# A change to a kernel

A Trainium2 kernel in raw Bass. Each change is traced through the code before it is run; then its result is given, and at the end why.

## The inputs

From the reference program:

~~~python
D_MODEL = 1024
BATCH = 1
SEQ = 512
DEPTH = 2
ATT_HEADS = 8
ATT_HEAD_DIM = 64
ATT_WIDTH = ATT_HEADS * ATT_HEAD_DIM
DILATED_PATTERNS = ((128, 1), (512, 4), (2048, 16))
ATT_BLOCK = 128
ROPE_THETA = 500000.0
ROPE_DIM = ATT_HEAD_DIM // 4
MLSTM_HEADS = 4
MLSTM_HEAD_DIM = 128
MLSTM_WIDTH = MLSTM_HEADS * MLSTM_HEAD_DIM
MLSTM_CHUNK = 64
CONV_WIDTH = 4
FORGET_BIAS = 3.0
D_FF = 4 * D_MODEL
NORM_EPS = 1e-6
COL_AQ = 0
COL_AK = COL_AQ + ATT_WIDTH
COL_AV = COL_AK + ATT_WIDTH
COL_MQ = COL_AV + ATT_WIDTH
COL_MK = COL_MQ + MLSTM_WIDTH
COL_MV = COL_MK + MLSTM_WIDTH
COL_MO = COL_MV + MLSTM_WIDTH
COL_MI = COL_MO + MLSTM_WIDTH
COL_MF = COL_MI + MLSTM_HEADS
COL_GA = COL_MF + MLSTM_HEADS
COL_GB = COL_GA + D_MODEL
D_IN = COL_GB + D_MODEL
DEPTH_2 = 1
SSD_HEADS = 16
SSD_HEAD_DIM = 64
SSD_INNER = SSD_HEADS * SSD_HEAD_DIM
SSD_GROUPS = 2
SSD_STATE = 128
SSD_CONV_DIM = SSD_INNER + 2 * SSD_GROUPS * SSD_STATE
SSD_CHUNK = 128
ATT_KV_HEADS = 2
IDX_HEADS = 4
def setup_inputs(seed=0):
    out = dict(first_inputs(seed))
    for name, value in second_inputs(seed + 1).items():
        if name != "x":
            out[name + "_2"] = value
    return out
def setup_inputs(seed=0):
    import zlib
    import numpy as np
    out = dict(_drawn_inputs(seed))
    spreads = {}
    factors = {'conv_b': 3.061}
    for name, (base, spread) in spreads.items():
        noise = np.random.default_rng([zlib.crc32(name.encode()), seed]).standard_normal(out[name].shape)
        drawn = base * np.exp(spread * noise) if base else spread * noise
        out[name] = jnp.asarray(drawn.astype(out[name].dtype))
    for name, factor in factors.items():
        out[name] = (out[name] * factor).astype(out[name].dtype)
    return out
~~~

## The kernel

This version passes the check below. Parts that the changes do not touch are left out, as marked.

~~~python
import math
from contextlib import ExitStack
import numpy as np
import concourse.bass as bass
from concourse import mybir
F32 = mybir.dt.float32
F32R = mybir.dt.float32r
I32 = mybir.dt.int32
ACT = mybir.ActivationFunctionType
ALU = mybir.AluOpType
AX = mybir.AxisListType
P = 128
T = 512
TT = T // P
D = 1024
KD = D // P
DEPTH = 2
EPS = 1e-6
BIG = 1e30
SLOT = 2048
UC = SLOT // KD
UT = UC // P
HEADS, HD = 8, 64
MH, MD = 4, 128
CONV = 4
DFF = 4 * D
AQ, AK, AV, MQ, MK, MV, MO = (512 * i for i in range(7))
MI = 3584
GA = MI + 2 * MH
GB = GA + D
# ... lines 31 to 33 left out
SH, SHD, SG = 16, 64, 2
# ... lines 35 to 42 left out
IH = 4
# ... lines 44 to 50 left out
C_ROT, C_QK, C_ST, C_KEEP, C_PAT = (P + 8 + P * i for i in range(5))
# ... lines 52 to 62 left out
    half = ROPE_DIM // 2
# ... lines 64 to 85 left out
    side, begin, budget = None, 0, 0
    def __init__(self, k, name, prev):
        self.k, self.name, self.prev, self.ends = k, name, prev, []
        self.base = dict(k.tallies.get(name, {}))
    def beside(self, side, begin, budget):
        self.side, self.begin, self.budget = side, begin, budget
        return begin + budget
    def share(self, n, steps):
        return self.begin + self.budget * n // steps
    def side_pe(self, pe, n, steps):
        if self.side:
            self.side.emit_pe(pe, self.share(n + 1, steps))
    def side_out(self, who, eng, n, steps):
        if self.side:
            self.side.emit_out(who, eng, self.share(n, steps))
# ... lines 101 to 105 left out
    def at(self, name, n):
        return self.sem(name), n + self.base.get(name, 0)
    def tally(self):
        return {}
    def settle(self):
        total = self.k.tallies.setdefault(self.name, {})
        for name, n in self.tally().items():
            total[name] = total.get(name, 0) + n
# ... lines 114 to 122 left out
    def __init__(self, nc, ctx):
        self.nc, self.ctx, self.named, self.tallies, self.tiles = nc, ctx, {}, {}, {}
        self.top = (nc.sbuf_base + 31) // 32 * 32
    def new_sem(self, name):
        return self.ctx.enter_context(self.nc.semaphore(name))
    def at(self, name, off, cols, dt=F32, parts=P):
# ... lines 129 to 135 left out
    def keep(self, name, cols, dt=F32):
# ... lines 137 to 143 left out
    def col(self, c):
        return self.pall[:, c:c + 1]
    def pick(self, h, n):
        return self.cst[0:n, C_ID + h:C_ID + h + 1].broadcast_to([n, P])
# ... lines 148 to 169 left out
    dst = k.wraw[:, slot * SLOT:slot * SLOT + n * cols].rearrange("p (k n) -> p k n", n=cols)
# ... lines 171 to 189 left out
def fm_unit(k, pe, u0, kt, cols, xh, xl, outs, ready=None, done=None, between=None):
# ... lines 191 to 232 left out
class Hand(Stage):
    ACC, SUMS, RSTD = 5, 6, 7
    def __init__(self, k, prev, tile, w, at, rstd, seed=KD - 1):
        super().__init__(k, "hand", prev)
        self.tile, self.w, self.rstd, self.seed = tile, w, rstd, seed
# ... lines 238 to 242 left out
        self.ends = [self.at("rstd", 1), self.at("recip", 1)]
# ... lines 244 to 250 left out
        act.activation(self.k.hh(t), self.x(t), ACT.Copy, scale=self.w(t)).then_inc(self.sem("hi"), 1)
# ... lines 252 to 260 left out
        t, ps = self.order[n], self.k.ps[:, self.ACC, :]
# ... lines 262 to 288 left out
          .then_inc(self.sem("spread"), 1)
    def act(self, act):
# ... lines 291 to 295 left out
        act.activation(k.root[:, 0:TT], k.ps[:, self.SUMS, 0:TT], ACT.Sqrt, bias=k.eps[:, 0:1],
                       scale=1.0 / D).then_inc(self.sem("root"), 1)
        act.wait_ge(*self.at("recip", 1))
        self.diagonals(act, self.diag, k.rtok, "diag")
        act.wait_ge(*self.at("spread", 1))
        act.activation(self.rstd, k.ps[:, self.RSTD, :], ACT.Copy).then_inc(self.sem("rstd"), 1)
# ... lines 302 to 309 left out
class TwoNorms(Hand):
    FIRST, ACC2 = 5, 4
    def __init__(self, k, prev, tile, w, w1, w1sq, at, rstd):
        super().__init__(k, prev, tile, w, at, rstd)
        self.w1, self.w1sq = w1, w1sq
        self.acc2, self.diag2 = self.sq[self.order[0]], self.sq[self.order[2]]
        self.r1, self.r2 = k.stat[:, 0:TT], k.stat[:, TT:2 * TT]
        self.m2, self.root2 = k.stat[:, 2 * TT:3 * TT], k.stat[:, 3 * TT:4 * TT]
# ... lines 318 to 320 left out
        t, ps = self.order[n], self.k.ps[:, self.ACC2, :]
# ... lines 322 to 346 left out
    def act(self, act):
# ... lines 348 to 352 left out
        act.activation(k.root[:, 0:TT], k.ps[:, self.SUMS, 0:TT], ACT.Sqrt, bias=k.eps[:, 0:1],
                       scale=1.0 / D).then_inc(self.sem("root"), 1)
        act.wait_ge(*self.at("first", 3))
        act.activation(self.root2, self.m2, ACT.Sqrt, bias=k.eps[:, 0:1], scale=1.0 / D)\
# ... lines 357 to 360 left out
        act.wait_ge(*self.at("spread", 1))
        act.activation(self.rstd, k.ps[:, self.RSTD, :], ACT.Copy).then_inc(self.sem("rstd"), 1)
# ... lines 363 to 375 left out
    def __init__(self, k, hand):
        super().__init__(k, "first_norm", [])
        self.hand = hand
        self.ends = [hand.at("normed", KD)]
# ... lines 380 to 386 left out
class LastNorm(Hand):
    SUMS, SLOTS = 7, 3
    def __init__(self, k, prev, tile, w, at):
        super(Hand, self).__init__(k, "hand", prev)
        self.tile, self.w = tile, w
        self.sq = [k.at(f"last_square{t}", at + t * T, T)[:, :] for t in range(self.SLOTS)]
        self.acc = k.at("last_sum", at + self.SLOTS * T, T)[:, :]
        self.ends = [self.at("recip", 1)]
    def tile_act(self, act, t):
# ... lines 396 to 400 left out
        act.activation(self.x(t), self.x(t), ACT.Copy, scale=self.w(t)).then_inc(self.sem("hi"), 1)
# ... lines 402 to 406 left out
    def add(self, dve, t):
        dve.wait_ge(*self.at("squared", t + 1))
        if t > 1:
            dve.wait_ge(*self.at("added", t - 1))
        dve.tensor_tensor(self.acc, self.acc, self.sq[(t - 1) % self.SLOTS], ALU.add).then_inc(self.sem("added"), 1)
    def act(self, act):
# ... lines 413 to 415 left out
        act.activation(k.root[:, 0:TT], k.ps[:, self.SUMS, 0:TT], ACT.Sqrt, bias=k.eps[:, 0:1],
                       scale=1.0 / D).then_inc(self.sem("root"), 1)
class Job:
    def __init__(self, who, evac, c=None, tm=None, need=(), rows=P, post=None):
        self.who, self.evac, self.c, self.tm, self.need, self.rows, self.post = who, evac, c, tm, need, rows, post
class Jobs(Stage):
# ... lines 422 to 424 left out
        self.units, self.jobs, self.pieces = [], [], []
# ... lines 426 to 428 left out
        self.hand, self.before, self.hooks = hand, before, {}
# ... lines 430 to 463 left out
    def ends_at(self, upto=None):
        n = sum(1 for job in self.jobs if upto is None or job.end <= upto)
        ends = [self.at(f"bank{b}", (n + 3 - b) // 4) for b in range(min(4, n))]
        return ends + [self.posted(self.jobs[n - 1])] if self.jobs[n - 1].posts else ends
    def read(self, job):
        return self.at(f"bank{job.n % 4}", job.n // 4 + 1)
    def posted(self, job):
        return self.at("post", job.posts)
    def sp(self, sp):
        for u, src, cols in self.units:
# ... lines 474 to 484 left out
    def lead_pe(self, pe, jobs):
        k = self.k
        wait_split(k, pe, jobs[0].u)
# ... lines 488 to 490 left out
        fm_lead(k, pe, jobs[0].u, jobs[0].kt, jobs[0].cols, self.hand, [k.ps[:, job.n, :] for job in jobs],
                [k.unit_used if job.last else self.sem("job") for job in jobs])
# ... lines 493 to 503 left out
    def step_pe(self, pe, job, t, i):
        k = self.k
        b, a = job.n % 4, k.slot(job.u) * SLOT + i * job.cols
        t0 = 0 if t is None else job.tm[0]
        if i == 0 and t in (None, t0):
            wait_split(k, pe, job.u)
            if job.n >= 4:
                pe.wait_ge(*self.at(f"bank{b}", job.n // 4))
# ... lines 512 to 519 left out
        else:
            _, t1, off, width, pitch = job.tm
# ... lines 522 to 532 left out
    def emit_out(self, who, eng, upto):
        while self.pos[who] < len(self.jobs) and self.jobs[self.pos[who]].end <= upto:
# ... lines 535 to 537 left out
            if job.who == who:
                self.done(eng, job)
                job.evac(eng, job.n % 4).then_inc(self.sem(f"bank{job.n % 4}"), 1)
            if who == "act":
                if job.last and not job.lead and job.u + 2 < self.k.units:
                    hi_unit(self.k, eng, job.u + 2, 0)
                if job.post:
# ... lines 545 to 554 stand in the diff
        self.jobs.emit_out("act", act, self.upto)
    def dve(self, dve):
        self.jobs.emit_out("dve", dve, self.upto)
class Rope(Stage):
    def __init__(self, k, name, prev, qk, t1, t2):
        super().__init__(k, name, prev)
        self.qk, self.t1, self.t2 = qk, t1, t2
        self.ends = [self.at("turned", 8)]
# ... lines 563 to 573 left out
    def dve(self, dve):
        k = self.k
        self.join(dve)
        for t in range(8):
            self.side_out("dve", dve, t, 8)
            scale = -HD ** -0.5 if t < 4 else 1.0
# ... lines 580 to 591 left out
class Attention(Stage):
    def __init__(self, k, name, prev, q, kk, v, mask, scr, ns, yhi, ylo, bias=None):
        super().__init__(k, name, prev)
        self.q, self.kk, self.v, self.mask, self.yhi, self.ylo, self.bias = q, kk, v, mask, yhi, ylo, bias
# ... lines 596 to 601 left out
        self.ends = [self.at("lo", self.pairs)]
        self.steps = 3 * (self.N + 3)
    PROBS, TURNED, ROW = TT * (TT + 1) // 2 * P, 13 * P, 3 * P
# ... lines 605 to 685 left out
    def act(self, act):
        k = self.k
        self.join(act)
        for n in range(self.N + 3):
# ... lines 690 to 707 left out
            if 0 <= m < self.N:
                p, i = divmod(m, TT)
                for j in range(2):
# ... lines 711 to 714 left out
                    dst = self.pt[:, a:a + (i + 1) * self.ROW].rearrange("p (b q) -> p b q", q=self.ROW)
                    act.activation(dst[:, :, 0:P],
# ... lines 717 to 725 stand in the diff
    def tap(self, t, j):
        a = t * (T + CONV - 1) + j
        return self.src[:, a:a + T]
    def act(self, act):
        k = self.k
        self.join(act)
# ... lines 732 to 737 stand in the diff
        for t in range(self.tiles):
            self.side_out("act", act, t + self.tiles, 2 * self.tiles)
            act.wait_ge(*self.at("taps", t + 1))
            d = self.dst[:, t * T:(t + 1) * T]
            act.activation(d, d, ACT.Silu).then_inc(self.sem("silu"), 1)
    def dve(self, dve):
        k = self.k
        self.join(dve)
        for t0 in range(0, self.tiles, 4):
            for j in range(1, CONV):
                self.side_out("dve", dve, t0 // 4 * 3 + j - 1, self.tiles // 4 * 3)
                for t in range(t0, t0 + 4):
                    d = self.dst[:, t * T:(t + 1) * T]
                    if j == 1:
                        dve.wait_ge(*self.at("tap", t + 1))
                    else:
                        dve.wait_ge(*self.at("part", t0 // 4 * 8 + (j - 2) * 4 + t - t0 + 1))
                    ins = dve.scalar_tensor_tensor(d, self.tap(t, j), k.col(self.wcol + j * self.tiles + t),
                                                   d, ALU.mult, ALU.add)
                    ins.then_inc(self.sem("taps" if j == CONV - 1 else "part"), 1)
    def pe(self, pe):
        self.side_pe(pe, 0, 1)
class Softplus(Stage):
    def __init__(self, k, name, prev, tmp, out, w, pre):
        super().__init__(k, name, prev)
        self.tmp, self.out, self.w, self.pre = tmp, out, w, pre
        self.ends = [self.at("step", 11)]
# ... lines 765 to 779 left out
        step = self.sem("step")
# ... lines 781 to 804 left out
    def __init__(self, k, name, prev, rows, p0, n, out):
        super().__init__(k, name, prev)
        self.rows, self.p0, self.n, self.out = rows, p0, n, out
        self.ends = [self.at("cols", 1)]
# ... lines 809 to 820 left out
        self.out(dve, self.k.ps[:, 7, 0:TT * self.n]).then_inc(self.sem("cols"), 1)
class Gates(Stage):
    def __init__(self, k, name, prev, sp, g8):
        super().__init__(k, name, prev)
        self.spf, self.g8 = sp, g8
        self.ends = [self.at("emt", 1)]
    def tally(self):
        return {"rows": 1, "scan": 6, "cols": 1, "acol": 1, "emt": 1}
    def pe(self, pe):
        k = self.k
        self.join(pe)
        for t in range(TT):
# ... lines 833 to 839 stand in the diff
                         k.const(C_ID)[0:MH, 0:MH])
# ... lines 841 to 851 stand in the diff
        dve.tensor_copy(m, k.ps[0:MH, 4, :]).then_inc(s, 1)
        dve.wait_ge(*self.at("scan", 1))
# ... lines 854 to 859 left out
        dve.tensor_tensor(ig, b, m, ALU.add).then_inc(s, 1)
        dve.wait_ge(*self.at("scan", 5))
        dve.tensor_scalar(b, ig, -1.0, 80.0, ALU.mult, ALU.min).then_inc(s, 1)
# ... lines 863 to 865 left out
    def act(self, act):
        k = self.k
        self.side_out("act", act, 1, 2)
        act.wait_ge(*self.at("cols", 1))
        act.wait_ge(*self.at("acol", 1))
        act.activation(k.acol[:, 16:32], k.ps[:, 7, 0:16], ACT.Exp).then_inc(self.sem("emt"), 1)
# ... lines 872 to 877 stand in the diff
        self.mo_ready = mo_ready
        self.e = k.at(f"{name}_decay", scr, 2 * T)
        self.sq = k.at(f"{name}_squares", scr, T)
        self.pt = k.at(f"{name}_weighted", scr + 2 * T, self.H_AT - 2 * T)
        self.hn = k.at(f"{name}_h", scr + self.H_AT, MH * T)
# ... lines 883 to 889 stand in the diff
                "stat": 5 * MH + 1, "out_gate": 1, "root": 1, "normed": 1}
    def num(self):
# ... lines 892 to 895 left out
    def pe(self, pe):
        k = self.k
# ... lines 898 to 905 stand in the diff
            for s in range(TT):
# ... lines 907 to 938 left out
    def dve(self, dve):
        k = self.k
        self.join(dve)
        st = k.stat
        step = self.sem("stat")
# ... lines 944 to 954 left out
        def weigh(h, s):
# ... lines 956 to 960 left out
            dve.scalar_tensor_tensor(self.weights(s, s * P, T), k.ps[:, 4 + n % 2, s * P:T],
                                     MD ** -0.5, self.e[:, n % 2 * T + s * P:(n % 2 + 1) * T],
# ... lines 963 to 978 stand in the diff
            den4 = den.rearrange("p (b t) -> p b t", b=2)
# ... lines 980 to 996 left out
            dve.wait_ge(*self.at("stat", ns))
# ... lines 998 to 1004 stand in the diff
           .then_inc(self.sem("out_gate"), 1)
        dve.wait_ge(*self.at("root", 1))
        dve.reciprocal(st[:, 48:64], st[:, 32:48]).then_inc(step, 1)
        dve.wait_ge(*self.at("stat", ns + 1))
        hn = self.hn[:, :].rearrange("p (g d) -> p g d", d=MD)
        dve.tensor_tensor(hn, hn, st[:, 48:64].unsqueeze(2).broadcast_to([P, 16, MD]), ALU.mult)\
# ... lines 1011 to 1017 stand in the diff
            dve.scalar_tensor_tensor(y, k.ps[:, 4 + h % 2, :], k.col(self.ncol + h),
                                     self.mo[:, h * T:(h + 1) * T], ALU.mult, ALU.mult)\
# ... lines 1020 to 1025 left out
    def act(self, act):
        k = self.k
        self.join(act)
        for h in range(MH):
            act.wait_ge(*self.at("spread", h + 1))
            act.activation(self.mb[:, h * T:(h + 1) * T], k.ps[:, 4 + h, :], ACT.Copy)\
# ... lines 1032 to 1047 stand in the diff
class Branches(Jobs):
    def __init__(self, k, name, hand, before, g, merged):
        super().__init__(k, name, [hand], hand, before)
        self.g, self.merged, self.gated, self.rstd = g, merged, 0, hand.rstd
        self.users = [None] * 4
        self.final = {}
    def tally(self):
        return {**super().tally(), "gated": self.gated}
    def gate(self, wgate, half, bias=None, free=()):
        k = self.k
        self.gates = []
        for j in range(2):
            jobs = []
            for t in range(2 * j, 2 * j + 2):
                waits = [self.read(self.users[t])] if self.users[t] else list(free)
                g = self.g[:, t * T:(t + 1) * T]
                def evac(dve, bank, g=g, waits=waits):
                    for s, v in waits:
                        dve.wait_ge(s, v)
                    return dve.tensor_tensor(g, k.ps[:, bank, :], self.rstd, ALU.mult)
                def post(act, g=g, t=t):
# ... lines 1069 to 1074 left out
    def up(self, wup, kt, y, half, add, need=(), free=()):
# ... lines 1076 to 1078 left out
        for j in range(nup):
            jobs = []
            for c in range(w // P):
                t = j * (w // P) + c
                waits = [self.posted(self.gates[t])] + (list(free) if t == 0 else [])
                if add:
                    self.gated += 1
                def evac(dve, bank, t=t, n=self.gated, waits=waits):
                    g = self.g[:, t * T:(t + 1) * T]
                    m = self.merged[:, (4 * half + t) * T:(4 * half + t + 1) * T]
                    for s, v in waits:
# ... lines 1090 to 1101 left out
    def __init__(self, k, name, prev, x, hi, lo, upto, tile, part=None):
        super().__init__(k, name, prev)
        self.x, self.hi, self.lo, self.upto, self.tile = x, hi, lo, upto, tile
        self.t0 = part.upto if part else 0
        if part:
            self.base = part.base
        self.ends = [self.at("lo", upto)]
# ... lines 1109 to 1125 left out
    def __init__(self, k, name, prev, w, x, xh, xl, read):
        super().__init__(k, name, prev)
        self.read = read
        self.w, self.x, self.xh, self.xl = w, x, xh, xl
        self.u0 = units(k, 4)
        self.ends = [self.at("added", 8)]
# ... lines 1132 to 1178 left out
class Up(Stage):
    def __init__(self, k, prev, hand, lead, free, src, n, fhi, flo, scr):
        super().__init__(k, "up", prev)
        self.rstd, self.lead, self.free = hand.rstd, hand if lead else None, free
        self.src, self.n, self.fhi, self.flo = src, n, fhi, flo
# ... lines 1184 to 1186 left out
        self.ends = [self.at("lo", n), self.at("hi", n)]
# ... lines 1188 to 1194 left out
    def pe(self, pe):
        k = self.k
        def unit(j, du):
# ... lines 1198 to 1200 left out
            if first:
                pe.wait_ge(*self.free(j))
# ... lines 1203 to 1209 left out
            fm_unit(k, pe, self.u0 + j, KD, UC, k.hh, k.hl, outs, between=between).then_inc(k.unit_used, 1)
# ... lines 1211 to 1240 left out
        rstd = self.rstd.unsqueeze(1).broadcast_to([P, UT, T])
# ... lines 1242 to 1258 left out
class Glu(Stage):
    def __init__(self, k, name, hand, free, src, n, fhi, flo, scr):
        super().__init__(k, name, [hand])
        self.lead, self.rstd, self.free = hand, hand.rstd, free
        self.src, self.n, self.fhi, self.flo = src, n, fhi, flo
        self.r, self.f = scr[0][:, :], scr[1][:, :]
        self.u0 = units(k, 2 * n)
        self.ends = [self.at("lo", n), self.at("hi", n)]
# ... lines 1267 to 1275 left out
    def pe(self, pe):
        k = self.k
        def pair(i):
            first = isinstance(i, int)
            for j in range(2):
                outs = [k.ps[:, 2 * j + c, :] for c in range(2)]
                wait_split(k, pe, self.u0 + j, i * 2)
                if first:
                    pe.wait_ge(*self.free(j))
# ... lines 1285 to 1290 left out
                fm_unit(k, pe, self.u0 + j, KD, UC, k.hh, k.hl, outs,
                        between=self.lead.spread if first else None).then_inc(k.unit_used, 1)
        self.pairs(pe, pair)
    def tiles(self, x, i):
        return x[:, bass.ds(i * (2 * T), 2 * T)]
# ... lines 1296 to 1309 left out
        rstd = self.rstd.unsqueeze(1).broadcast_to([P, UT, T])
# ... lines 1311 to 1331 left out
    def __init__(self, k, name, prev, up, src, n, fhi, flo):
        super().__init__(k, name, prev)
        self.up = up
        self.src, self.n, self.fhi, self.flo = src, n, fhi, flo
        self.u0 = units(k, n)
        self.ends = [self.at("added", 8)]
# ... lines 1338 to 1411 left out
    def __init__(self, k, name, sets, table, first, at):
        super().__init__(k, name, [])
        self.sets, self.table, self.first = sets, table, first
        self.prow = [k.at(f"{name}_rows{i}", at + i * P, P) for i in range(len(sets))]
        self.ends = [self.at("cols", 1 + len(sets) + 2 + DEPTH)]
# ... lines 1417 to 1432 left out
        dve.memset(k.eps[:, :], EPS).then_inc(self.sem("cols"), 1)
        dve.wait_ge(*self.at("turned", 1))
        for i, (_, dst) in enumerate(self.sets):
            dve.tensor_copy(dst, k.ps[:, 7, i * P:i * P + NPC]).then_inc(self.sem("cols"), 1)
# ... lines 1437 to 1439 left out
        dve.tensor_tensor(k.fw[:, 0:KD], first, second, ALU.mult).then_inc(self.sem("cols"), 1)
        dve.tensor_tensor(k.fw[:, KD:2 * KD], first, first, ALU.mult).then_inc(self.sem("cols"), 1)
# ... lines 1442 to 1444 left out
               .then_inc(self.sem("cols"), 1)
class Spread(Stage):
    def __init__(self, k, name, prev, bcasts):
        super().__init__(k, name, prev)
        self.bcasts = bcasts
        self.ends = [self.at("landed", 16 * len(bcasts))]
# ... lines 1451 to 1453 left out
        for dst, src in self.bcasts:
            act.dma_start(dst, src).then_inc(self.sem("landed"), 16)
class Fill(Stage):
    def __init__(self, k, name, prev, fills):
        super().__init__(k, name, prev)
        self.fills = fills
        self.ends = [self.at("filled", len(fills))]
# ... lines 1461 to 1467 left out
    def __init__(self, k, name, prev, x, table, params):
        super().__init__(k, name, prev)
        self.x, self.table, self.params = x, table, params
        self.xtm = k.at("setup_x", 0, TT * D)
        self.ends = [self.at("table", 16)]
# ... lines 1473 to 1516 left out
    def __init__(self, k, name, prev, positions, table, at):
        super().__init__(k, name, prev)
        self.positions, self.table = positions, table
        self.posi = k.at("setup_positions", at, T, I32)
        self.w = [k.at(f"setup_w{i}", at + (i + 1) * T, T) for i in range(4)]
        self.ends = [self.at("step", 16)]
# ... lines 1523 to 1527 left out
        step = self.sem("step")
# ... lines 1529 to 1541 left out
        for out, turn, shift in ((rs, 0.0, 0.0), (rc, 0.25, math.pi / 2)):
# ... lines 1543 to 1551 left out
    def __init__(self, k, name, prev, angles):
        super().__init__(k, name, prev)
        self.rs, self.rc = angles.w[2], angles.w[3]
# ... lines 1555 to 1565 left out
    def __init__(self, k, name, prev, c, xs, bt, cb, rows, s):
        super().__init__(k, name, prev)
        self.c, self.xs, self.bt, self.cb, self.rows, self.s = c, xs, bt, cb, rows, s
        self.ends = [self.at("tm_act", 5), self.at("tm_dve", 5), self.at("step", 10),
                     self.at("exps", 4), self.at("cb", 2)]
# ... lines 1571 to 1602 left out
        tr.then_inc(self.sem("cols"), 1)
# ... lines 1604 to 1616 left out
        act.activation(self.s["A"], self.s["a_log"], ACT.Exp).then_inc(self.sem("exps"), 1)
# ... lines 1618 to 1629 left out
        step = self.sem("step")
# ... lines 1631 to 1670 left out
        self.ends = [self.at("normed", TT)]
# ... lines 1672 to 1714 left out
        bank = lambda b: k.ps[:, b:b + 2, :].rearrange("p b (h d) -> p (b h) d", d=SHD)
# ... lines 1716 to 1768 left out
            dve.tensor_tensor(xdt, x, s["D"].unsqueeze(2).broadcast_to([P, SH, SHD]), ALU.mult)\
# ... lines 1770 to 1800 left out
class SsdOut(Stage):
    def __init__(self, k, name, prev, y, wcol, yhi, ylo):
        super().__init__(k, name, prev)
        self.y, self.wcol, self.yhi, self.ylo = y, wcol, yhi, ylo
        self.ends = [self.at("lo", KD)]
# ... lines 1806 to 1817 left out
    def act(self, act):
        k = self.k
        self.join(act)
        for c in range(KD):
            act.wait_ge(*self.at("turned", c + 1))
            act.activation(self.yhi[:, c * T:(c + 1) * T], k.ps[:, 4 + c % 4, :], ACT.Copy,
                           scale=k.col(self.wcol + c)).then_inc(self.sem("hi"), 1)
# ... lines 1825 to 1832 left out
class PoolMix(Stage):
    def __init__(self, k, name, prev, u, a, b, pooled, wsrc, w, scol, yhi, ylo):
        super().__init__(k, name, prev)
        self.u, self.ab, self.pooled, self.wsrc, self.w = u, (a, b), pooled, wsrc, w
        self.scol, self.yhi, self.ylo = scol, yhi, ylo
        self.ends = [self.at("lo", len(WINDOWS))]
# ... lines 1839 to 1849 left out
    def act(self, act):
# ... lines 1851 to 1853 left out
        for g in range(len(WINDOWS)):
            self.side_out("act", act, g + 1, 5)
            act.wait_ge(*self.at("mixed", g + 1))
            act.activation(self.yhi[:, g * T:(g + 1) * T], k.ps[:, 4 + g, :], ACT.Copy,
                           scale=k.col(self.scol + g)).then_inc(self.sem("hi"), 1)
# ... lines 1859 to 1861 left out
        step = self.sem("step")
# ... lines 1863 to 1891 left out
class Dup(Stage):
    def __init__(self, k, name, prev, pairs):
        super().__init__(k, name, prev)
        self.pairs = pairs
        self.ends = [self.at("copied", 16 * len(pairs))]
    def act(self, act):
        self.join(act)
        for dst, src in self.pairs:
            act.dma_start(dst, src).then_inc(self.sem("copied"), 16)
class Select(Stage):
    def __init__(self, k, name, prev, qi, ki, wi, r, sc, m8):
        super().__init__(k, name, prev)
        self.qi, self.ki, self.wi, self.r, self.sc, self.m8 = qi, ki, wi, r, sc, m8
        self.ends = [self.at("mask", TT - 1)]
# ... lines 1906 to 1975 left out
    def __init__(self, k, name, prev, norm, out):
        super().__init__(k, name, prev)
        self.norm, self.out = norm, out
        self.y = k.at("store_y", 0, TT * D)
# ... lines 1980 to 2018 left out
def weight(w, l, r0, rows, c0, cols):
    v = w[bass.ds(l, 1), r0:r0 + rows, bass.ds(c0, cols)] if isinstance(r0, int) else \
        w[bass.ds(l, 1), bass.ds(r0, rows), bass.ds(c0, cols)]
    return v.rearrange("l (k p) n -> p (l k) n", p=P)
def rows_of(w, l, a, n):
    return w[bass.ds(l, 1), a:a + n * P].rearrange("l (a p) -> (l a) p", p=P)
def emit(k, stages):
    with k.nc.Block(no_gpsimd_drain=True) as block:
# ... lines 2027 to 2041 left out
                s.pe(pe)
# ... lines 2043 to 2049 stand in the diff
S_FIN1, S_N1, S_CW, S_CB, S_SN, S_PS, S_N2, S_FIN2 = 0, 8, 16, 64, 76, 84, 88, 96
def adder(k, st):
    def add(cls, *a, prev=None, **kw):
        stage = cls(k, *a[:1], st[-1:] if prev is None else prev, *a[1:], **kw)
        stage.settle()
        st.append(stage)
        return stage
# ... lines 2057 to 2081 left out
def first_layer(k, l, A, st, before, angles):
    add = adder(k, st)
    o_qk, o_v = 0, 4096
    o_mv = o_v + 2048
    o_mo = up32(o_mv + TT * MH * (MD + 1))
    o_cv = o_mo + 2048
    o_ya = up32(o_cv + 8 * (T + CONV - 1))
    o_scr = o_ya + 4096
    o_vb = o_scr + 6144
    c0 = l * NPC
    qk = k.at("qk", o_qk, 8 * T)
    v = k.at("v", o_v, TT * 512)
    mv = k.at("mv", o_mv, TT * MH * (MD + 1))
    mo = k.at("mo", o_mo, 4 * T)
    cv = k.at("conv_in", o_cv, 8 * (T + CONV - 1))
    mqk = k.at("conv_out", o_qk, 8 * T)
# ... lines 2098 to 2104 stand in the diff
    hand.settle()
    st.append(hand)
    spread = add(Spread, "spread", [(vb[:, a:a + n], A["b_in"][l:l + 1, c:c + n].broadcast_to([P, n]))
# ... lines 2108 to 2110 left out
    fill = add(Fill, "fill", [(mv[:, :].rearrange("p (g d) -> p g d", d=MD + 1)[:, :, MD:MD + 1], 1.0),
                              (cv3[:, :, 0:CONV - 1], 0.0)], prev=[])
    w_in = A["w_in"]
    g, merged = k.at("gate", o_scr + Mlstm.SCRATCH, 4 * T), k.at("merged", o_cv, 8 * T)
# ... lines 2115 to 2123 stand in the diff
        def evac(dve, bank):
            dst = v[:, :].rearrange("p (t f) -> p t f", t=TT)[:, 2 * half:2 * half + 2, j * UC:(j + 1) * UC]
            return dve.tensor_tensor(dst, k.ps[:, bank, :].rearrange("p (t f) -> p t f", t=2),
                                     k.rtok[:, 2 * half:2 * half + 2].unsqueeze(2).broadcast_to([P, 2, UC]), ALU.mult)
        return Job("dve", evac, tm=(2 * half, 2 * half + 2, 0, UC, UC))
    def conv_in(t):
        a = t * (T + CONV - 1) + CONV - 1
        return biased(cv[:, a:a + T], t, B1 + 12 + t)
    def values(j, half):
        def evac(dve, bank):
            for s, n in spread.ends:
                dve.wait_ge(s, n)
            bias = vb[:, j * UC:(j + 1) * UC].rearrange("p (h d) -> p h d", d=MD)
            src = k.ps[:, bank, :].rearrange("p (t h d) -> p t h d", t=2, h=2)
            for t in range(2):
                tok = 2 * half + t
                ins = dve.scalar_tensor_tensor(mv4[:, tok, 2 * j:2 * j + 2, 0:MD], src[:, t], k.rtok[:, tok:tok + 1],
# ... lines 2141 to 2150 stand in the diff
        for s, n in spread.ends:
            dve.wait_ge(s, n)
        return dve.tensor_tensor(
            g8.rearrange("p (t f) -> p t f", f=8), cols.rearrange("p (t f) -> p t f", f=8),
# ... lines 2155 to 2192 stand in the diff
        -1.0, None, ALU.mult))
# ... lines 2194 to 2209 stand in the diff
    add(Rest, "last_turn", side)
    split = add(Split, "split_mixed", merged, *mix, 8, lambda t: side.read(side.final[t]), part)
    proj = add(OutProj, "out", lambda c, n: weight(A["w_out"], l, 0, D, c, n), split, tiles(mix[0]), tiles(mix[1]),
# ... lines 2213 to 2218 left out
    before = proj
    for half in range(2):
        up = Up(k, [hand], hand, half == 0, lambda j, before=before, half=half: before.tile(2 * j + (1 if half else 5)),
# ... lines 2222 to 2224 left out
        before = add(Down, "down", up, lambda j, i, half=half: weight(
            A["w_ff2"], l, i * 256 + (half * DFF // 2 + j * 256), 256, 0, D), 8, *f)
    return before
def second_layer(k, A, out, st, before):
    add = adder(k, st)
    l = 0
    c0 = DEPTH * NPC
# ... lines 2232 to 2234 left out
    o_scr = o_c + 12 * T
# ... lines 2236 to 2245 left out
    s, at = {}, 0
# ... lines 2247 to 2253 left out
    rstd = k.cos[:, :]
    before.hand = hand = TwoNorms(k, [before], before.tile, lambda t: k.fw[:, t:t + 1],
                                  lambda t: k.col(c0 + S_FIN1 + t), lambda t: k.fw[:, KD + t:KD + t + 1], 20480, rstd)
    hand.settle()
    st.append(hand)
    spread = add(Spread, "spread", [
# ... lines 2260 to 2263 left out
    w_in = A["w_in_2"]
# ... lines 2265 to 2279 left out
    def plain(c0, cols, jobs):
        return side.unit(weight(w_in, l, 0, D, c0, cols), KD, cols, k.hh, k.hl, jobs)
    def silu_z(j, half):
        def evac(act, bank):
            for t in range(2):
                tok = 2 * half + t
                ins = act.activation(sz[:, tok * D + j * UC:tok * D + (j + 1) * UC], k.ps[:, bank, t * UC:(t + 1) * UC],
                                     ACT.Silu, scale=k.rtok[:, tok:tok + 1])
            return ins
        return Job("act", evac, tm=(2 * half, 2 * half + 2, 0, UC, UC))
    def scaled(dve, dst, bank, p=slice(0, P), scale=1.0):
        return dve.scalar_tensor_tensor(dst, k.ps[p, bank, :], scale, rstd[p], ALU.mult, ALU.mult)
# ... lines 2292 to 2303 left out
    def dt_out(dve, cols):
        for sem, n in spread.ends:
# ... lines 2306 to 2343 left out
    def tiles(x):
        return lambda i: x[:, i * T:(i + 1) * T]
# ... lines 2346 to 2350 left out
    def gate(b, half):
        side.gate(lambda c: weight(w_in, l, 0, D, G2 + b * D + c, UC), half, free=ssd_out.ends)
    def up(b, w, kt, y, half, need):
        return side.up(lambda c, n: weight(A[w], l, 0, kt * P, c, n), kt, (tiles(y[0]), tiles(y[1])), half, b > 0,
                       need=need.ends if half == 0 else (), free=ssd_out.ends)
# ... lines 2356 to 2444 left out
~~~

## The check

Each version is built for the chip and then run in the instruction-level simulator with its race detector on. The run must end, and the outputs must be finite and agree with the reference within bounds. A version can fail by a data race, a semaphore race, a deadlock, NaN or inf, wrong values, a read of memory that it has not written, or a refusal by the build. The simulator fills memory that was never written with NaN and refuses most reads of bytes that still belong to an earlier tile.

## Change 1, to the kernel above

~~~diff
--- before.py
+++ after.py
@@ -545,10 +545,10 @@
                     eng.wait_ge(*self.read(job))
                     job.post(eng).then_inc(self.sem("post"), 1)
 class Rest(Stage):
-    def __init__(self, k, name, prev, jobs, upto=None):
+    def __init__(self, k, name, prev, jobs, upto=None, ends=None):
         super().__init__(k, name, prev)
         self.jobs, self.upto = jobs, upto or len(jobs.pieces)
-        self.ends = [e for p in prev for e in p.ends] + jobs.ends_at(upto)
+        self.ends = [e for p in prev for e in p.ends] + jobs.ends_at(ends or upto)
     def pe(self, pe):
         self.jobs.emit_pe(pe, self.upto)
     def act(self, act):
@@ -717,9 +717,9 @@
                                    k.ps[:, 6, 0:(i + 1) * P].rearrange("p (b q) -> p b q", q=P),
                                    ACT.Copy).then_inc(self.sem("copied"), 1)
 class Conv(Stage):
-    def __init__(self, k, name, prev, src, dst, tiles, wcol, bcol):
+    def __init__(self, k, name, prev, src, dst, tiles, wcol, bcol, ready=None):
         super().__init__(k, name, prev)
-        self.src, self.dst, self.tiles, self.wcol, self.bcol = src, dst, tiles, wcol, bcol
+        self.src, self.dst, self.tiles, self.wcol, self.bcol, self.ready = src, dst, tiles, wcol, bcol, ready
         self.ends = [self.at("silu", tiles)]
     def tally(self):
         return {"tap": self.tiles, "part": 2 * self.tiles, "taps": self.tiles, "silu": self.tiles}
@@ -732,6 +732,8 @@
         for t in range(self.tiles):
             if t % 4 == 0:
                 self.side_out("act", act, t // 4 * 3, self.tiles // 4 * 3)
+            if self.ready:
+                act.wait_ge(*self.ready(t))
             act.activation(self.dst[:, t * T:(t + 1) * T], self.tap(t, 0), ACT.Identity,
                            bias=k.col(self.bcol + t), scale=k.col(self.wcol + t))\
                .then_inc(self.sem("tap"), 1)
@@ -833,7 +835,7 @@
             pe.transpose(k.ps[0:MH, 4, t * P:(t + 1) * P], self.spf[:, t * MH:(t + 1) * MH], k.const(C_ID))
             tr = pe.transpose(k.ps[0:MH, 5, t * P:(t + 1) * P], self.g8[:, t * 8:t * 8 + MH], k.const(C_ID))
         tr.then_inc(self.sem("rows"), 1)
-        self.side_pe(pe, 0, 2)
+        self.side_pe(pe, 0, 1)
         pe.wait_ge(*self.at("scan", 6))
         for t in range(TT):
             pe.transpose(k.ps[:, 6, t * MH:(t + 1) * MH], k.gr[0:MH, 2 * T + t * P:2 * T + (t + 1) * P],
@@ -841,11 +843,11 @@
             tr = pe.transpose(k.ps[:, 7, t * MH:(t + 1) * MH], k.gr[0:MH, t * P:(t + 1) * P],
                               k.const(C_ID)[0:MH, 0:MH])
         tr.then_inc(self.sem("cols"), 1)
-        self.side_pe(pe, 1, 2)
     def dve(self, dve):
         k = self.k
         self.side_out("dve", dve, 0, 2)
-        b, ig, a, m = (k.gr[0:MH, i * T:(i + 1) * T] for i in range(4))
+        b, ig, a = (k.gr[0:MH, i * T:(i + 1) * T] for i in range(3))
+        m = k.gm[0:MH, :]
         s = self.sem("scan")
         self.join(dve)
         dve.wait_ge(*self.at("rows", 1))
@@ -872,6 +874,7 @@
 class Mlstm(Stage):
     H_AT = 2 * T + TT * (TT + 1) // 2 * P
     SCRATCH = H_AT + MH * T
+    AHEAD = MH
     def __init__(self, k, name, prev, qk, v, mo, mo_ready, scr, mb, yhi, ylo, ncol):
         super().__init__(k, name, prev)
         self.qk, self.v, self.mo, self.yhi, self.ylo, self.ncol = qk, v, mo, yhi, ylo, ncol
@@ -883,7 +886,7 @@
         self.mb = k.at(f"{name}_maxima", mb, MH * T)
         self.yt = k.at(f"{name}_y", mb, MH * T)
         self.ends = [self.at("lo", MH), self.at("hi", MH)]
-        self.steps = MH * (TT + 1) + MH + 4
+        self.steps = self.AHEAD + MH * (TT + 1) + MH + 4
     def tally(self):
         return {**{name: MH for name in ("spread", "maxima", "sums", "h", "ssq", "fm", "yt", "hi", "lo")},
                 **{name: MH * TT for name in ("gap0", "gap", "decay", "scores", "weighted")},
@@ -898,8 +901,10 @@
         self.join(pe)
         step = 0
         for h in range(MH):
-            pe.matmul(k.ps[:, 4 + h, :], k.pick(h, MH), k.gr[0:MH, 3 * T:4 * T], start=True, stop=True)\
+            pe.matmul(k.ps[:, 4 + h, :], k.pick(h, MH), k.gm[0:MH, :], start=True, stop=True)\
               .then_inc(self.sem("spread"), 1)
+            self.side_pe(pe, step, self.steps)
+            step += 1
         for h in range(MH):
             if h == 0:
                 pe.wait_ge(*self.at("maxima", MH))
@@ -963,16 +968,17 @@
                                      ALU.mult, ALU.mult).then_inc(self.sem("weighted"), 1)
         for h in range(MH):
             if h == 0:
+                self.side_out("dve", dve, self.AHEAD, self.steps)
                 dve.wait_ge(*self.at("maxima", MH))
             else:
                 dve.wait_ge(*self.at("ssq", h))
             gap(h, 0)
             for s in range(TT):
-                self.side_out("dve", dve, h * (TT + 1) + s, self.steps)
+                self.side_out("dve", dve, self.AHEAD + h * (TT + 1) + s, self.steps)
                 if s + 1 < TT:
                     gap(h, s + 1)
                 weigh(h, s)
-            self.side_out("dve", dve, h * (TT + 1) + TT, self.steps)
+            self.side_out("dve", dve, self.AHEAD + h * (TT + 1) + TT, self.steps)
             dve.wait_ge(*self.at("sums", h + 1))
             num = self.num()
             den = st[:, h * TT:(h + 1) * TT]
@@ -998,7 +1004,7 @@
             dve.tensor_reduce(st[:, 16 + h * TT:16 + (h + 1) * TT],
                               self.sq[:, :].rearrange("p (t d) -> p t d", d=MD), AX.X, ALU.add)\
                .then_inc(self.sem("ssq"), 1)
-        self.side_out("dve", dve, MH * (TT + 1), self.steps)
+        self.side_out("dve", dve, self.AHEAD + MH * (TT + 1), self.steps)
         for ready, value in self.mo_ready:
             dve.wait_ge(ready, value)
         dve.tensor_scalar(self.mo[:, :], self.mo[:, :], 0.5, 0.5, ALU.mult, ALU.add)\
@@ -1011,7 +1017,7 @@
            .then_inc(self.sem("normed"), 1)
         for h in range(MH):
             y = self.yt[:, h * T:(h + 1) * T]
-            self.side_out("dve", dve, MH * (TT + 1) + 3 + h, self.steps)
+            self.side_out("dve", dve, self.AHEAD + MH * (TT + 1) + 3 + h, self.steps)
             dve.wait_ge(*self.at("fm", h + 1))
             if h == 0:
                 dve.wait_ge(*self.at("out_gate", 1))
@@ -1032,16 +1038,16 @@
                .then_inc(self.sem("maxima"), 1)
         for n in range(MH * TT):
             h, s = divmod(n, TT)
-            self.side_out("act", act, h * (TT + 1) + s, self.steps)
+            self.side_out("act", act, self.AHEAD + h * (TT + 1) + s, self.steps)
             act.wait_ge(*self.at("gap", n + 1))
             e = self.e[:, n % 2 * T + s * P:(n % 2 + 1) * T]
             act.activation(e, e, ACT.Exp, scale=-1.0).then_inc(self.sem("decay"), 1)
-        self.side_out("act", act, MH * (TT + 1), self.steps)
+        self.side_out("act", act, self.AHEAD + MH * (TT + 1), self.steps)
         act.wait_ge(*self.at("ssq", MH))
         act.activation(k.stat[:, 32:48], k.stat[:, 16:32], ACT.Sqrt, bias=k.eps[:, 0:1], scale=1.0 / MD)\
            .then_inc(self.sem("root"), 1)
         for h in range(MH):
-            self.side_out("act", act, MH * (TT + 1) + 3 + h, self.steps)
+            self.side_out("act", act, self.AHEAD + MH * (TT + 1) + 3 + h, self.steps)
             act.wait_ge(*self.at("yt", h + 1))
             act.activation(self.yhi[:, h * T:(h + 1) * T], self.yt[:, h * T:(h + 1) * T], ACT.Copy)\
                .then_inc(self.sem("hi"), 1)
@@ -2043,7 +2049,7 @@
         @block.gpsimd
         def _(pool):
             lo_units(k, pool, k.units)
-BESIDE1 = {"rope": 11, "att": 38, "conv": 15, "forget": 5, "gates": 7, "mlstm": 42}
+BESIDE1 = {"turn": 2, "forget": 5, "gates": 9, "rope": 14, "att": 40, "conv": 16, "mlstm": 54}
 BESIDE2 = {"conv": 18, "dt": 5, "prep": 9, "ssd": 38, "select": 50, "att": 24, "pool": 12}
 NPC = 104
 NMIX, CW, CB, MN, NMLP, B1, B2 = 0, 8, 40, 48, 52, 60, 88
@@ -2098,7 +2104,8 @@
     vb = k.at("token_bias", o_vb, 520)
     rstd = k.at("rstd", 25184, T)[:, :]
     tmp = k.at("softplus_tmp", o_scr, 512)
-    k.gr = k.at("gate_rows", o_scr + Mlstm.H_AT, 4 * T)
+    k.gr = k.at("gate_rows", o_scr + Mlstm.H_AT, 3 * T)
+    k.gm = k.at("gate_maxima", o_mo + 2 * T, T)
     ya = [k.at(f"ya_{p}", o_ya + i * 2048, 2048, F32R) for i, p in enumerate(("hi", "lo"))]
     yb = [k.at(f"yb_{p}", o_qk + i * 2048, 2048, F32R) for i, p in enumerate(("hi", "lo"))]
     before.hand = hand = Hand(k, [before], before.tile, norm_col(k, l, NMIX), 20480, rstd)
@@ -2115,9 +2122,12 @@
     side = Branches(k, "side", hand, before, g, merged)
     def plain(c0, cols, jobs):
         return side.unit(weight(w_in, l, 0, D, c0, cols), KD, cols, k.hh, k.hl, jobs)
-    def scaled(dst, c, post=None):
-        return Job("dve", lambda dve, bank: dve.tensor_tensor(dst, k.ps[:, bank, :], rstd, ALU.mult), c=c % UT,
-                   post=post)
+    def scaled(dst, c, post=None, waits=()):
+        def evac(dve, bank):
+            for s, n in waits:
+                dve.wait_ge(s, n)
+            return dve.tensor_tensor(dst, k.ps[:, bank, :], rstd, ALU.mult)
+        return Job("dve", evac, c=c % UT, post=post)
     def biased(dst, c, bcol):
         return scaled(dst, c, lambda act: act.activation(dst, dst, ACT.Identity, bias=k.col(c0 + bcol)))
     def att_values(j, half):
@@ -2141,10 +2151,10 @@
                                                bias, ALU.mult, ALU.add)
             return ins
         return Job("dve", evac, tm=(2 * half, 2 * half + 2, 0, UC, UC))
-    def out_gate(t):
+    def out_gate(t, waits=()):
         dst = mo[:, t * T:(t + 1) * T]
         return scaled(dst, t, lambda act: act.activation(
-            dst, dst, ACT.Tanh, scale=0.5, bias=k.hbias[:, l * 20 + t:l * 20 + t + 1]))
+            dst, dst, ACT.Tanh, scale=0.5, bias=k.hbias[:, l * 20 + t:l * 20 + t + 1]), waits)
     g8 = k.small[:, 0:32]
     grows = k.at("input_forget_rows", o_mo + 3 * T, T)
     def gate_out(dve, cols):
@@ -2155,38 +2165,34 @@
             vb[:, 512:520].unsqueeze(1).broadcast_to([P, TT, 8]), ALU.add)
     for j in range(4):
         plain(AQ + j * UC, UC, [biased(qk[:, t * T:(t + 1) * T], t, B1 + t) for t in (2 * j, 2 * j + 1)])
-    for j in range(2):
-        qkv_at = plain(AV + j * UC, UC, [att_values(j, 0), att_values(j, 1)])
     side.hooks = {side.jobs[2].end: [hand.sums], side.jobs[2].end + 2: [hand.spread]} if l == 0 else \
         {1: [hand.sums], side.jobs[2].end: [hand.spread]}
-    for j in range(4):
-        plain(MQ + j * UC, UC, [conv_in(2 * j), conv_in(2 * j + 1)])
     gates_at = plain(MI, 8, [Job("dve", lambda dve, bank: dve.tensor_tensor(
         grows[0:8, :], k.ps[0:8, bank, :], rstd[0:8], ALU.mult), c=0, rows=8)])
     for j in range(2):
+        qkv_at = plain(AV + j * UC, UC, [att_values(j, 0), att_values(j, 1)])
+    for j in range(4):
+        plain(MQ + j * UC, UC, [conv_in(2 * j), conv_in(2 * j + 1)])
+    cv_jobs = side.jobs[-8:]
+    for j in range(2):
         values_at = plain(MV + j * UC, UC, [values(j, 0), values(j, 1)])
-    for j in range(2):
-        plain(MO + j * UC, UC, [out_gate(2 * j), out_gate(2 * j + 1)])
-    mo_ready = [side.posted(side.jobs[-1])]
+    plain(MO, UC, [out_gate(0), out_gate(1)])
+    def tiles(x):
+        return lambda i: x[:, i * T:(i + 1) * T]
+    def gate(n, half, free):
+        gcol, b0 = ((GA, 4), (GB, 12))[n]
+        side.gate(lambda c: weight(w_in, l, 0, D, gcol + c, UC), half,
+                  bias=lambda t: k.hbias[:, l * 20 + b0 + t:l * 20 + b0 + t + 1], free=free)
+    def up(n, half, need, free):
+        w, y = (("w_proj_att", ya), ("w_proj_mlstm", yb))[n]
+        side.up(lambda c, cols: weight(A[w], l, 0, 512, c, cols), 4, (tiles(y[0]), tiles(y[1])), half, n > 0,
+                need=need, free=free)
     if l == 0:
         st.append(Rotary(k, "rotary", [angles], angles))
     st.append(side)
-    rest = add(Rest, "to_rope", side, qkv_at, prev=[])
-    t1, t2 = k.at("rope_cos", o_scr, 2 * T), k.at("rope_sin", o_scr + 2 * T, 2 * T)
-    rope = add(Rope, "rope", qk, t1, t2, prev=[rest, st[2]] if l == 0 else [rest])
-    at = rope.beside(side, qkv_at, BESIDE1["rope"])
-    def head(x, t0):
-        return lambda h: x[h % 2 * HD:(h % 2 + 1) * HD, (t0 + h // 2) * T:(t0 + h // 2 + 1) * T]
-    att = add(Attention, "att", head(qk, 0), head(qk, 4), lambda b, h: v[:, b * 512 + h * HD:b * 512 + (h + 1) * HD],
-              lambda i: k.cst[:, C_PAT + (TT - 1 - i) * P:C_PAT + TT * P], o_scr, o_mo, *ya,
-              bias=lambda p: k.col(c0 + B1 + 8 + p))
-    at = att.beside(side, at, BESIDE1["att"])
-    def tiles(x):
-        return lambda i: x[:, i * T:(i + 1) * T]
-    add(Rest, "to_conv", side, gates_at)
+    rest = add(Rest, "to_gates", side, gates_at + BESIDE1["turn"], gates_at, prev=[])
+    at = gates_at + BESIDE1["turn"]
     add(Turn, "turn", grows, 0, 8, gate_out)
-    conv = add(Conv, "conv", cv, mqk, 8, c0 + CW, c0 + CB)
-    at = conv.beside(side, max(at, gates_at), BESIDE1["conv"])
     spf = k.small[:, 32:48]
     forget = add(Softplus, "softplus", tmp, spf, 16, lambda dve, x2: dve.tensor_scalar(
         x2.rearrange("p (t f) -> p t f", f=MH), g8.rearrange("p (t f) -> p t f", f=8)[:, :, MH:2 * MH],
@@ -2194,16 +2200,36 @@
     at = forget.beside(side, at, BESIDE1["forget"])
     gates = add(Gates, "gates", spf, g8)
     at = gates.beside(side, at, BESIDE1["gates"])
-    rest = add(Rest, "to_mlstm", side, values_at)
-    mlstm = add(Mlstm, "mlstm", mqk, mv, mo, mo_ready, o_scr, o_v, *yb, c0 + MN)
+    rest = add(Rest, "to_rope", side, max(at, qkv_at))
+    t1, t2 = k.at("rope_cos", o_scr, 2 * T), k.at("rope_sin", o_scr + 2 * T, 2 * T)
+    rope = add(Rope, "rope", qk, t1, t2, prev=[rest, st[2]] if l == 0 else [rest])
+    at = rope.beside(side, max(at, qkv_at), BESIDE1["rope"])
+    def head(x, t0):
+        return lambda h: x[h % 2 * HD:(h % 2 + 1) * HD, (t0 + h // 2) * T:(t0 + h // 2 + 1) * T]
+    att = add(Attention, "att", head(qk, 0), head(qk, 4), lambda b, h: v[:, b * 512 + h * HD:b * 512 + (h + 1) * HD],
+              lambda i: k.cst[:, C_PAT + (TT - 1 - i) * P:C_PAT + TT * P], o_scr, o_mo, *ya,
+              bias=lambda p: k.col(c0 + B1 + 8 + p))
+    at = att.beside(side, at, BESIDE1["att"])
+    conv = Conv(k, "conv", [att], cv, mqk, 8, c0 + CW, c0 + CB, lambda t: side.posted(cv_jobs[t]))
+    conv.settle()
+    st.append(conv)
+    at = conv.beside(side, at, BESIDE1["conv"])
+    mlstm = Mlstm(k, "mlstm", [conv], mqk, mv, mo, [], o_scr, o_v, *yb, c0 + MN)
+    gate(0, 0, att.ends)
+    up(0, 0, att.ends, conv.ends)
+    plain(MO + UC, UC, [out_gate(2, [mlstm.at("spread", MH)]), out_gate(3)])
+    mlstm.mo_ready = [side.posted(side.jobs[-1])]
+    gate(0, 1, ())
+    up(0, 1, (), ())
+    gate(1, 0, ())
+    up(1, 0, mlstm.ends, ())
+    gate(1, 1, ())
+    up(1, 1, (), ())
+    side.settle()
+    assert at >= values_at
+    mlstm.settle()
+    st.append(mlstm)
     at = mlstm.beside(side, at, BESIDE1["mlstm"])
-    for n, (b0, gcol, w, y, need) in enumerate(((4, GA, "w_proj_att", ya, att), (12, GB, "w_proj_mlstm", yb, mlstm))):
-        for half in range(2):
-            side.gate(lambda c, gcol=gcol: weight(w_in, l, 0, D, gcol + c, UC), half,
-                      bias=lambda t, b0=b0: k.hbias[:, l * 20 + b0 + t:l * 20 + b0 + t + 1], free=att.ends)
-            side.up(lambda c, cols, w=w: weight(A[w], l, 0, 512, c, cols), 4, (tiles(y[0]), tiles(y[1])), half,
-                    n > 0, need=need.ends if half == 0 else (), free=conv.ends)
-    side.settle()
     mix = [k.at(f"mixed_{p}", at, 4096, F32R) for at, p in ((o_ya, "hi"), (o_v, "lo"))]
     add(Rest, "branches", side, side.final[3].end)
     part = add(Split, "split_mixed", merged, *mix, 4, lambda t: side.read(side.final[t]))
~~~

### Trace

1. Hunks in order.
 - `Rest` gains `ends`, so its advertised end can lie below what it emits.
 - `Conv` gains `ready(t)`, an ACT wait before each first tap.
 - `Gates` emits its PE side share once, before the `scan` wait. `m` moves from `k.gr` column block 3 to `k.gm`.
 - `Mlstm` gets `AHEAD` = 4. PE emits side pieces between the four `spread` matmuls (banks 4 to 7), and all DVE and ACT shares shift by 4. Steps go from 28 to 32.
 - `BESIDE1` gets new budgets.
 - `k.gr` shrinks to 3T. `k.gm` is `o_mo + 2T`, width T.
 - `scaled` and `out_gate` accept waits.
 - The projection order becomes QK, MI, AV, MQ, MV, MO (half), gate, up, MO (half), gate, up, and so on.
 - The stage order becomes turn, softplus, gates, rope, att, conv, mlstm. The rests `to_conv` and `to_mlstm` go.

2. Numbering. Jobs are QK 0-7, MI 8, AV 9-12, MQ 13-20, MV 21-24, MO 25-26, gate 27-30, up 31-34, MO 35-36. Pieces per job are left out. The budgets 2+5+9 = 16 over four AV jobs suggest 4 per full job and 2 for a `kt` = 4 job, which is a working value only. Counted from `qkv_at`: MQ ends at 32, MV 48, MO 56, gate 72, up 80, MO 88, gate 104, up 112, gate 128. Stages end at rope 14, att 54, conv 70, mlstm 124.

3. Gates on PE: can pieces up to 16 block before `scan`? Job n needs the bank of job n-4. Job 12 needs job 8, whose evacuation `to_gates` already demands through `ends_at(gates_at)`. Jobs 9 to 11 need 5 to 7, also evacuated. No cycle.

4. `ends=gates_at` with `upto` two pieces further: Turn needs only `grows`, written by job 8. n = 9 gives bank0 three reads and the other banks two, which includes job 8. That covers Turn's input.

5. Does `k.gm` have its writer before its reader? `dve.tensor_copy(m, k.ps[0:MH, 4, :])` writes it on 4 partitions and PE reads `k.gm[0:MH, :]` in `spread`. The later scan steps and `emt` wait for it; rope joins a rest whose ends hold `gates.ends`; att, conv and mlstm follow. Ordered. Both are SBUF F32 operands, as before.

6. Can something overwrite it meanwhile? Block 2 of `mo` is `out_gate(2)`, whose evacuation waits `mlstm.at("spread", MH)`, the fourth increment, on matmuls that complete in order. That closes the side write. Block 3 (`grows`) is rewritten by `out_gate(3)`, long after Turn. The other writer is Attention's `ns` region, starting at `o_mo`. Its width is in left-out lines. In the older order the MI job wrote `o_mo + 3T` beside attention, so the width was at most 3T; whether it is at most 2T is not printed.

7. `out_gate(0)` and `out_gate(1)` have no waits and write `mo` 0 to 2T. Are they emitted inside attention? Attention has `3 * (self.N + 3)` = 57 steps for N = 16. DVE's largest share is 40*57//57 = 40, position 54. Job 25 ends at 52, so its evacuation is emitted at step 57 (40*57//57 = 40), in the last trip. Job 26 ends at 56 and falls into conv, which joins `att`. Job 25 therefore lands at attention's end. Its safety depends on where attention's last use of `ns` stands, and those lines are left out. This stays open.

8. `k.acol` and its `emt` columns now live across rope and att. No printed line of those stages writes `k.acol`; their DVE bodies are mostly left out.

9. Conv lost `to_conv`. ACT waits `side.posted(cv_jobs[t])` before tap t, and DVE waits `tap` t+1, so both readers of `cv` follow the post. Conv DVE shares reach 54 + 16*5//6 = 67, covering gate jobs 27 and 28, whose `att.ends` wait is already met. The `up` evacuation with `conv.ends` ends at 74 and is not emitted inside conv, so DVE does not wait for its own taps.

10. ACT at t = 4 of conv has share 62 and posts job 27, needing its DVE evacuation. DVE emits that at share(3, 6) = 62, before waiting for tap 5. PE's job 29 needs unit 15 split, whose `hi_unit` ACT also emits at 62. No cycle.

11. Mlstm lost `to_mlstm`: who orders `mv`? PE starts jobs 25 to 28 by waiting on the banks of jobs 21 to 24, the `values` evacuations. Job 28 starts at 60, before PE's 70. PE has therefore seen all four before reading `mv`. That closes it, and `assert at >= values_at` holds (70 against 48).

12. AHEAD pieces: 54*4//32 = 6, so PE goes to 76, jobs 30 to 32. These need banks of 26, 27 and 28, emitted by conv's DVE share 67. No piece there needs an evacuation that waits on `spread`. DVE's share(4) is 76 as well; `up` jobs 31 and 32 wait for gate posts 27 and 28, which conv's ACT share 54+15 = 69 emitted. ACT can copy maxima meanwhile. No deadlock.

13. Later mlstm: `out_gate(3)` ends at 88. ACT's last decay share is 54*23//32 = 38, position 108, so its post is emitted before DVE waits `mo_ready`. `up(1, 0, mlstm.ends)` could hang PE if emitted inside mlstm; its first piece is 128 against the stage's end at 124. Clear.

14. `g` spans `o_scr` + 4352 to 6400, over the first 256 columns of `vb`. The `values` evacuations read `vb` on DVE, and PE waits their banks before the gate matmuls whose evacuations write `g`; that orders reads before writes. Second-half `up` with empty `free` follows DVE's earlier `conv.ends` wait.

15. Weighing: every printed dependency has a wait, and the piece counts leave the hanging cases outside their stages. The riskiest access is `out_gate(0)` writing `mo` block 0 in attention's last trip, a possible race with `ns`; next is `k.gm` surviving `ns`. No printed line shows either conflict. The strongest closed risk is `mo` block 2, closed by `[mlstm.at("spread", MH)]`. The forecast is a pass, with a data race as the main alternative.

Verdict before the run: it passes the check (chance of passing: 57 in 100).

### Result

The version deadlocked.

~~~text
DeadlockException: Deadlock detected!
simulate(): machine quiescent with 44 timeline(s) still parked — deadlock:
  core 0 I-1079: parked on SemWait { wait: SyncWait { sync_type: semaphore, id: 115, ant_name: Some("side_bank1"), wait_mode: sem_ge_imm, wait_value: Some(8), wait_reg: None }, receive_overhead_ns: 8 }
  core 0 I-16567: parked on SemWait { wait: SyncWait { sync_type: semaphore, id: 102, ant_name: Some("unit_hi_done"), wait_mode: sem_ge_reg, wait_value: None, wait_reg: Some("Pool_tmp_16564") }, receive_overhead_ns: 35 }
  core 0 I-241: parked on SemWait { wait: SyncWait { sync_type: semaphore, id: 103, ant_name: Some("unit_split"), wait_mode: sem_ge_imm, wait_value: Some(18), wait_reg: None }, receive_overhead_ns: 0 }
  core 0 I-3418: parked on SemWait { wait: SyncWait { sync_type: semaphore, id: 124, ant_name: Some("conv_silu"), wait_mode: sem_ge_imm, wait_value: Some(8), wait_reg: None }, receive_overhead_ns: 11 }
[cut]
~~~

## Trying a fix

`I-1079` waits for `side_bank1` at 8, the eighth bank 1 evacuation, job 29 (a gate job); `I-3418` waits for `conv_silu` at 8. The message is cut and names no engine for these two instructions. With the trace's working piece counts job 29 ends at 68. ACT's silu loop reaches share 54 + 16 * 14 // 16 = 68 at t = 6 and waits there to post it, so `silu` stays at 6. DVE's last share in `Conv` is 54 + 16 * 5 // 6 = 67; it then joins `mlstm`, which needs eight. The change placed gate jobs there. The repair has to make DVE emit every job that ACT can post inside `Conv`. Doing so in `Conv.dve` covers both layers; a tuned budget would hold only for one piece count.

~~~diff
--- before.py
+++ after.py
@@ -758,4 +758,5 @@
                                                    d, ALU.mult, ALU.add)
                     ins.then_inc(self.sem("taps" if j == CONV - 1 else "part"), 1)
+        self.side_out("dve", dve, 2 * self.tiles - 1, 2 * self.tiles)
     def pe(self, pe):
         self.side_pe(pe, 0, 1)
~~~

DVE now reaches share 69, ACT's own last one, so job 29 is evacuated before the `mlstm` join. PE already reaches 70, and the evacuation waits only for `att.ends` and PE. The call follows all taps, so ACT's earlier taps cannot be held up. Job 31 ends at 74 and stays outside. New risks are a second-layer job falling at DVE's added shares and a later `mlstm` wait or race that the deadlock hid; a pass is somewhat more likely. Chance of passing: 66 in 100.

The patched version passed the check.

The run confirms that matching DVE's last share in `Conv` to ACT's ends the hang, and that no later `mlstm` wait or race stood behind it; the patched version was not run on a chip. The patch cures the fault and keeps the new job and stage order. It only moves the evacuations up to that share ahead of DVE's next join. The one line also acts on the second layer's `Conv`, where no run showed a hang.

## Why change 1 failed

The rule comes from the code: DVE has to issue an evacuation before any wait that depends on ACT passing the post of that job. Before the change the first gate job ended past conv's last share, so none fell inside conv. The removed `to_mlstm` was no guard for conv: it stood after `softplus` and `gates`, and the rule then held for the jobs whose posts fell inside conv, as the kernel passed. The Trainium skill's page "PSUM — Partial Sum Buffer" gives the ScalarE and VectorE queues as strict FIFO, so a chip would hang too (not run).

The trace in hindsight. Step 10 tested only t = 4 of the tap loop, where both shares are 62, and closed with "No cycle". The trips of the silu loop were never compared with DVE's shares. Step 9 had computed DVE's 67, "covering gate jobs 27 and 28", and step 12 used "conv's ACT share 54+15 = 69", but only as help for `up` jobs. Job 29, between them under step 2's own numbering, was passed over. Running t = 6 against DVE's last share and the next join would have shown the hang; the piece size was a working value, but the message's job number fits it.

Step 12's "No deadlock" assumed that ACT finishes conv, and step 15's claim that the piece counts leave the hanging cases outside their stages fails on the same job. Step 13 used 23 for the last decay index; AHEAD + 3 * 5 + 3 is 22, giving 54 * 22 // 32 = 37 and position 107, still past 88. The race left open in steps 7 and 15 was not what the run reported; the patched version keeps those lines, and its pass shows no race there.

To carry over. When side work is interleaved into stages by per-engine shares, compare each engine's last share before the next join: if ACT's share includes a post whose DVE evacuation falls after DVE's join on output that ACT issues behind that post, the two hang.
